# Two-layer trunk: top-k attention, convolution, pooling and expert mixture

A Trainium2 kernel in raw Bass, and a series of changes to it. Each change is traced through the code, then its result is given.

Each of the two layers normalizes rows, projects them in six column groups, and combines attention limited to top-k keys with a 31-tap convolution and a pooling branch before a routed expert stage. Weight pieces stream into `raw`; ScalarE's `hi` and VectorE's `lo` split each into two float32r parts, and PE accumulates three products of them in PSUM. The convolution has two halves in `acc`: for half 0 ScalarE writes tap 0, then scales shifted rows into the four `product` slots and Pool adds them, and VectorE adds the remaining half-0 taps and all of half 1. Attention runs as 32 units (four query blocks of eight heads) that pass between PE, VectorE and ScalarE, with convolution, pooling and weight splits placed at fixed unit steps. Many buffers share the columns of one `arena`, and explicit semaphore counts alone order the engines.

## The inputs

The reference program's inputs, by name, type and shape:

~~~text
x: float32 [1, 512, 1024]
norm1_g: float32 [2, 1024]
w_in: float32 [2, 1024, 2888]
pool_w: float32 [2, 4, 64, 64]
pool_scale: float32 [2, 256]
dw_w: float32 [2, 31, 256]
dw_b: float32 [2, 256]
conv_ln_g: float32 [2, 256]
conv_ln_b: float32 [2, 256]
pw_w: float32 [2, 256, 256]
pw_b: float32 [2, 256]
w_out: float32 [2, 1024, 1024]
norm2_g: float32 [2, 1024]
rg_w: float32 [2, 1024, 4]
rg_b: float32 [2, 4]
re_w: float32 [2, 1024, 16]
re_b: float32 [2, 16]
w_gate: float32 [2, 4, 4, 1024, 512]
w_up: float32 [2, 4, 4, 1024, 512]
w_down: float32 [2, 4, 4, 512, 1024]
final_g: float32 [1024]
~~~

## The kernel

This version passes the check below. Parts that the changes do not touch are left out, as marked.

~~~python
from contextlib import ExitStack
import numpy as np
import concourse.bass as bass
from concourse import mybir
F32 = mybir.dt.float32
F32R = mybir.dt.float32r
I32 = mybir.dt.int32
ALU = mybir.AluOpType
ACT = mybir.ActivationFunctionType
AX = mybir.AxisListType.X
P = 128
D = 1024
SEQ = 512
DEPTH = 2
TT = SEQ // P
DC = D // P
HEADS, HD = 8, 64
CHUNK = 64
TOPK = min(256, SEQ // 4)
ROUNDS = TOPK // 8
CW = 256
TAPS = 31
NG, NE, TOPE = 4, 4, 2
E = NG * NE
HID = 512
EPS = 1e-6
ATT_SCALE = float(HD) ** -0.5
IDX_SCALE = float(HD) ** -0.5 * float(HEADS) ** -0.5
NEG_INADM, NEG_TAKEN, NEG_TEST = -3.0e38, -3.4e38, -3.3e38
MASKED = -1.0e30
G_CONV, G_QI, G_KI, G_K, G_Q, G_V = range(6)
GROUPS = [(2376, 512), (1536, 512), (2048, 328), (512, 512), (0, 512), (1024, 512)]
PIECES_GROUP = 4
PIECES_IN = PIECES_GROUP * len(GROUPS)
PIECES_MIX = PIECES_IN + 8
PIECES_E = 12
PIECES_L = PIECES_MIX + E * PIECES_E
RAW = 12
SHARE = 6
RING_E = 2 * RAW
SPL = 4
EXTRA = (TOPE * SEQ - E) // P
TILES = E + EXTRA
KEYS = [P * (b + 1) for b in range(TT)]
SC_AT = [None, 0, 256, 640]
SCORES = 1152
UNITS = TT * HEADS
TAPS_A = 18
TAPS_V = 2 * TAPS - TAPS_A
OUT_SPLIT = (9, 16, 24, 26)
VECS = TAPS + 5
V_DWB, V_LNG, V_LNB, V_PWB, V_PSC = range(TAPS, TAPS + 5)
C_ID, C_TRI, C_ONE, C_IOTA = 0, 128, 256, 384
C_REV, C_TOK, C_PW, C_PH = 512, 516, 520, 522
C_N = C_PH + 32
A_HROW = 0
A_QT, A_KT = 0, 2048
A_V = 4096
A_KI = 6144
A_P = A_KI
A_HPAD = 7168
A_ACC = A_HPAD + 2 * 542
A_SQ = A_ACC + 1024
A_U = A_SQ + 1024
A_UT = A_U + 2 * 528
A_SC = A_UT + 2 * 528
A_MB0 = A_SC + SCORES
A_L = A_MB0 + 128
A_PT = A_L + 1024
A_O = A_PT + 1024
A_N = A_O + 512
A_Y = A_L
def trunk(nc, t, out):
    with ExitStack() as ctx:
        def sb(name, shape, dt=F32):
            return ctx.enter_context(nc.sbuf_tensor(name, shape, dt))
        def sem(name):
            return ctx.enter_context(nc.semaphore(name))
        arena = sb("arena", [P, A_N])
        x = sb("x_sb", [P, TT, D])
        a_hi = sb("a_hi", [P, DC, SEQ], F32R)
        a_lo = sb("a_lo", [P, DC, SEQ], F32R)
        raw = sb("raw", [P, RAW, 1024])
        w_hi = sb("w_hi", [P, SPL, 1024], F32R)
# ... lines 85 to 92 left out
        rb = sb("rb", [P, DEPTH, 20])
        chan = sb("chan", [P, DEPTH, 2, VECS])
        widx = sb("widx", [P, TT, HEADS])
        top8 = sb("top8", [P, 3, 8])
# ... lines 97 to 104 left out
        ps = ctx.enter_context(nc.psum_tensor("ps", [P, 8, 512], F32))
        h2d = [nc.dram_tensor(f"h2_rows{l}", (SEQ, D), F32, kind="Internal").ap() for l in range(DEPTH)]
        yd = nc.dram_tensor("y_rows", (TILES * P, D), F32, kind="Internal").ap()
        def ar(at, n, *dims):
            v = arena[:, at:at + n]
            if len(dims) == 2:
                return v.rearrange("p (a n) -> p a n", a=dims[0])
            return v
# ... lines 113 to 142 left out
        SIDE_MIX, SIDE_ROWS = 6, 10
        at = A_SC
        R = {}
# ... lines 146 to 212 left out
        def cnt(i, per, c):
            return c if i is None else i * per + c
# ... lines 215 to 222 left out
        def place(S, i, n, w=1024):
            if S is not main:
                slot = n % SPL
            else:
                slot = slot_of[n if i is None else n + 2 * RING_E]
            if slot >= RAW:
                return side[slot - RAW]
            return raw[:, slot, 0:w].rearrange("p (a n) -> p a n", a=2)
# ... lines 231 to 238 left out
        def load(sp, S, i, n, sources, w=1024):
# ... lines 240 to 248 left out
            for a, src in enumerate(sources):
                sp.dma_start(dst[:, a, :], src).then_inc(landed(S, i, n)[0], 16)
        def load_in(sp, l, n, g, j):
            c0, w = GROUPS[g]
            load(sp, main, None, n, [t["w_in"][l, (2 * j + a) * P:(2 * j + a + 1) * P, c0:c0 + w] for a in range(2)], 2 * w)
        def load_out(sp, l, n, j):
            load(sp, main, None, n, [t["w_out"][l, j * P:(j + 1) * P, a * 512:(a + 1) * 512] for a in range(2)])
        def load_gu(sp, S, l, i, n, e, c):
            load(sp, S, i, n, [t[w][bass.ds(e + l * E, 1), c * P:(c + 1) * P, :].rearrange("a p n -> (a p) n")
                               for w in ("w_gate", "w_up")])
        def load_down(sp, S, l, i, n, e, j):
            load(sp, S, i, n, [t["w_down"][bass.ds(e + l * E, 1), j * P:(j + 1) * P, a * 512:(a + 1) * 512]
                               .rearrange("a p n -> (a p) n") for a in range(2)])
        def split_slot(w_part, n, w):
            return w_part[:, n % SPL, 0:w].rearrange("p (a n) -> p a n", a=2)
        def hi(eng, S, i, n, w=1024):
            eng.wait_ge(*landed(S, i, n))
            if i is not None or n >= SPL:
                eng.wait_ge(S.w_used, cnt(i, RING_E, n - SPL + 1))
            nc.scalar.activation(split_slot(w_hi, n, w), place(S, i, n, w), ACT.Copy).then_inc(S.w_hi_set, 1)
        def lo(eng, S, i, n, w=1024):
            eng.wait_ge(S.w_hi_set, cnt(i, RING_E, n + 1))
            nc.vector.tensor_tensor(split_slot(w_lo, n, w), place(S, i, n, w), split_slot(w_hi, n, w).bitcast(F32),
                                    ALU.subtract).then_inc(S.w_lo_set, 1)
        def use(pe, S, i, n):
            pe.wait_ge(S.w_lo_set, cnt(i, RING_E, n + 1))
        def three(o, lh, ll, rh, rl, start, stop):
            nc.tensor.matmul(o, lh, rh, start=start, stop=False)
            nc.tensor.matmul(o, lh, rl, start=False, stop=False)
            return nc.tensor.matmul(o, ll, rh, start=False, stop=stop)
        def bank_ready(eng, l, g, m):
            banks = 3 if g == G_KI else 4
            if m == banks - 1:
                eng.wait_ge(w_used, l * PIECES_L + (g + 1) * PIECES_GROUP)
            else:
                eng.wait_ge(proj_ready, 17 * l + 3 * g - (g > G_KI) + m + 1)
# ... lines 285 to 300 left out
                def load_expert_piece(k):
                    e, c = ((k - 8) // PIECES_E, (k - 8) % PIECES_E) if k >= 8 else (-1, k)
                    if c < 8:
                        load_gu(sp, main, l, None, n + k, e + 1, c)
                    else:
                        load_down(sp, main, l, None, n + k, e, c - 8)
# ... lines 307 to 348 left out
        def _(pool):
            g = nc.gpsimd
            g.memset(warm[:], 1.0).then_inc(pads, 1)
            def gain_load(k):
                src = t["final_g"] if k == 2 * DEPTH else t["norm2_g" if k % 2 else "norm1_g"][k // 2]
                pool.dma_start(gain[:], src.partition_broadcast(P)).then_inc(gain_in, 16)
            gain_load(0)
            pool.dma_start(cst[:], t["shape_constants"]).then_inc(cst_in, 16)
            pool.dma_start(vrows[0:TAPS], t["dw_w"].rearrange("l k c -> k l c")).then_inc(chan_in, 16)
            for row, name in ((V_DWB, "dw_b"), (V_LNG, "conv_ln_g"), (V_LNB, "conv_ln_b"), (V_PWB, "pw_b"), (V_PSC, "pool_scale")):
                pool.dma_start(vrows[row:row + 1], t[name].unsqueeze(0)).then_inc(chan_in, 16)
            for v in (hpad[:, :, 0:30], u[:, :, 0:16], ut[:, :, 0:16], pbd[:], acc):
                g.memset(v, 0.0).then_inc(pads, 1)
            g.memset(mask[0], 0.0).then_inc(pads, 1)
# ... lines 363 to 371 left out
                for h in range(2):
                    pool.dma_start(pbd[h * 64:(h + 1) * 64, l, :, h * 64:(h + 1) * 64],
                                   t["pool_w"][l, h::2].rearrange("g c d -> c g d")).then_inc(pbd_in, 16)
            for j in range(EXTRA):
                pool.dma_start(yd[(E + j) * P:(E + j + 1) * P, :], acc.rearrange("p a n -> p (a n)")).then_inc(y_zero, 16)
            for l in range(DEPTH):
                if l:
                    pool.wait_ge(pw_ready, 2 * l)
                pool.dma_start(pw[:], t["pw_w"][l].rearrange("(c p) n -> p c n", p=P)).then_inc(pw_in, 16)
                for k in range(1, TAPS_A):
                    pool.wait_ge(conv_mul, TAPS_A * l + k + 1)
                    if k >= 2:
                        pool.wait_ge(conv_sum, (TAPS_A - 1) * l + k - 1)
                    g.tensor_tensor(acc[:, 0, :], acc[:, 0, :], product[:, k % 4, :], ALU.add).then_inc(conv_sum, 1)
                k = 2 * l + 1
                pool.wait_ge(hrow_set, 4 * k)
                gain_load(k)
                for tt in range(TT):
                    pool.wait_ge(hrow_set, 4 * k + tt + 1)
                    pool.dma_start(h2d[l][tt * P:(tt + 1) * P, :], hrow[:, tt, :]).then_inc(h2_stored, 16)
                gain_load(k + 1)
                pool.wait_ge(tab_set, l + 1)
                pool.wait_ge(h2_stored, 16 * TT * (l + 1))
                def gather(S, col, i, c):
                    if i is not None or c > 0:
                        pool.wait_ge(S.xt_ready, cnt(i, 4, 2 * c))
                    pool.indirect_dma_start(xg, None, h2d[l], bass.IndirectOffsetOnAxis(ap=tab[:, col:col + 1], axis=0)
                                            ).then_inc(S.xg_in, 16)
                def store(S, tile, i, c):
                    pool.wait_ge(S.y_set_a, cnt(i, 2, c))
                    pool.wait_ge(S.y_set_v, cnt(i, 2, c))
                    pool.dma_start(yd[tile * P:(tile + 1) * P, :], ysb).then_inc(S.y_stored, 16)
# ... lines 404 to 426 left out
        def _(pe):
            T = nc.tensor
            def norm_transposes(k):
                for tt in range(TT):
                    pe.wait_ge(hrow_set, 4 * k + tt + 1)
                    for c in range(DC):
                        if k % 2 and tt == 0:
                            pe.wait_ge(x_mixed, 8 * (k // 2) + c + 1)
                        mm = T.transpose(ps[:, c, tt * P:(tt + 1) * P], hrow[:, tt, c * P:(c + 1) * P], ident)
                        if tt == TT - 1:
                            mm.then_inc(ht_ready, 1)
            def project(l, g, banks):
                w = GROUPS[g][1]
                cols = [(0, 72), (72, P), (200, P)] if g == G_KI else [(m * P, P) for m in range(4)]
                n = l * PIECES_L + g * PIECES_GROUP
                for j in range(PIECES_GROUP):
                    use(pe, main, None, n + j)
                    if g == G_CONV:
                        pe.wait_ge(ht_lo, 16 * l + (4 if j == 0 else 2 * (j + 1)))
                    for a in range(2):
                        c = 2 * j + a
# ... lines 448 to 499 left out
            def tile_act(S, i, c):
                pe.wait_ge(S.act_set, cnt(i, 2, c + 1))
                for q in range(4):
                    mm = T.transpose(ps[:, 4, q * P:(q + 1) * P], act[:, q * P:(q + 1) * P], ident)
                mm.then_inc(S.at_ready, 1)
# ... lines 505 to 525 left out
            for l in range(DEPTH):
# ... lines 527 to 554 left out
                def turn_o(b):
                    pe.wait_ge(o_set, TT * l + b + 1)
                    if b:
                        pe.wait_ge(o_lo_set, TT * l + b)
                    for j in range(4):
                        mm = T.transpose(ps[:, 2, j * P:(j + 1) * P], osb[:, j * P:(j + 1) * P], ident)
                    mm.then_inc(ot_ready, 1)
                def other(s):
                    if s == 6:
                        pe.wait_ge(conv_tap, TAPS_V * (l + 1))
                        for m in range(2):
                            mm = T.matmul(ps[:, 3, :], ones, acc[:, m, :], start=(m == 0), stop=(m == 1))
                        mm.then_inc(mean_ready, 1)
                    if s == 10:
                        pe.wait_ge(ln_sq, 2 * (l + 1))
                        for m in range(2):
                            mm = T.matmul(ps[:, 3, :], ones, sq[:, m, :], start=(m == 0), stop=(m == 1))
                        mm.then_inc(var_ready, 1)
                    if s in (17, 20):
                        m = (17, 20).index(s)
                        if m == 0:
                            pe.wait_ge(ln_y, 2 * (l + 1))
                            pe.wait_ge(pw_in, 16 * (l + 1))
                        else:
                            pe.wait_ge(pw_lo, 2 * l + 1)
                        for c in range(2):
                            mm = T.matmul(ps[:, 3, :], pw[:, c, m * P:(m + 1) * P], sq[:, c, :], start=(c == 0), stop=(c == 1))
                        mm.then_inc(pw_ready, 1)
                    if s in (27, 30):
                        m = (27, 30).index(s)
                        if m == 0:
                            pe.wait_ge(pw_lo, 2 * (l + 1))
                            pe.wait_ge(pool_d, l + 1)
                            pe.wait_ge(pbd_in, 16 * 2 * DEPTH)
                        else:
                            pe.wait_ge(pool_lo, 2 * l + 1)
                        T.matmul(ps[:, 3, :], pbd[:, l, m, :], ut[:, m, 16:528], start=True, stop=True).then_inc(pool_ready, 1)
                for s in range(UNITS + 2):
# ... lines 593 to 608 left out
                    if s >= 2:
# ... lines 610 to 613 left out
                        pe.wait_ge(pt_set, UNITS * l + w + 1)
                        if h == 0 and b >= 2:
                            pe.wait_ge(o_set, TT * l + b - 1)
                        for kb in range(b + 1):
                            mm = T.matmul(ps[:, b % 2, h * HD:(h + 1) * HD], pT[:, w % 2, kb * P:(kb + 1) * P],
                                          v_sb[:, kb, h * HD:(h + 1) * HD], start=(kb == 0), stop=(kb == b))
                        mm.then_inc(pv_ready, 1)
                    if s >= 11 and (s - 11) % HEADS == 0:
                        turn_o((s - 11) // HEADS)
                turn_o(TT - 1)
                pe.wait_ge(pool_lo, 2 * (l + 1))
                pe.wait_ge(o_lo_set, TT * (l + 1))
                n = l * PIECES_L + PIECES_IN
                for j in range(8):
                    use(pe, main, None, n + j)
# ... lines 629 to 646 left out
                def step(i, e):
                    m = n + e * PIECES_E
                    tile_gu(main, i, te + e + 1, m, tx + e + 1)
                    tile_rows(main, i, tx + e + 2)
                    tile_down(main, i, te + e, m + 8)
                    tile_act(main, i, te + e + 1)
# ... lines 653 to 669 left out
        def _(sc):
            A = nc.scalar
# ... lines 672 to 684 left out
            def norm_hi(k):
                for c in range(DC):
                    sc.wait_ge(ht_ready, DC * k + c + 1)
                    A.activation(a_hi[:, c, :], ps[:, c, :], ACT.Copy).then_inc(ht_hi, 1)
            def tile_xt(S, i, c):
                for h in range(2):
                    sc.wait_ge(S.xt_ready, cnt(i, 4, 2 * c + h + 1))
                    A.activation(a_hi[:, 4 * h:4 * h + 4, 0:P], ps[:, 2 + h, :].rearrange("p (q n) -> p q n", q=4),
                                 ACT.Copy).then_inc(S.xt_hi, 1)
            def tile_silu(S, i, n):
                sc.wait_ge(S.w_used, cnt(i, RING_E, n + 8))
                A.activation(slu, ps[:, 0, :], ACT.Silu).then_inc(S.silu_set, 1)
            def tile_at(S, i, c):
                sc.wait_ge(S.at_ready, cnt(i, 2, c + 1))
                A.activation(a_hi[:, 0:4, P:2 * P], ps[:, 4, :].rearrange("p (q n) -> p q n", q=4),
                             ACT.Copy).then_inc(S.at_hi, 1)
            def tile_y(S, i, c, n):
                sc.wait_ge(S.w_used, cnt(i, RING_E, n + 4))
                if i is not None or c:
                    sc.wait_ge(S.y_stored, cnt(i, 32, 16 * c))
                A.activation(ysb[:, 0:512], ps[:, 5, :], ACT.Copy).then_inc(S.y_set_a, 1)
            for l in range(DEPTH):
                n0 = l * PIECES_L
                if l == 0:
                    sc.wait_ge(pads, 1)
                else:
                    for j in range(4):
                        hi(sc, main, None, n0 + j)
                norm_act(2 * l, (lambda tt: sc.wait_ge(x_in[tt], 16)) if l == 0 else
                         (lambda tt: sc.wait_ge(x_moe, 2 * TT * (l - 1) + 2 * (tt + 1))))
                if l == 0:
                    for j in range(4):
                        hi(sc, main, None, j)
                norm_hi(2 * l)
                for j in range(4, 8):
                    hi(sc, main, None, n0 + j)
                for m in range(2):
                    bank_ready(sc, l, G_CONV, 2 + m)
                    A.activation(lsb[:, m, :], ps[:, 2 + m, :], ACT.Sigmoid).then_inc(sig_set, 1)
                def taps(a, b):
                    for k in range(a, b):
                        src, w = hpad[:, 0, k:k + SEQ], chan[:, l, 0, k:k + 1]
                        if k == 0:
                            sc.wait_ge(glu_set, 2 * l + 1)
                            if l == 0:
                                sc.wait_ge(y_zero, 16 * EXTRA)
                            A.activation(acc[:, 0, :], src, ACT.Identity, scale=w,
                                         bias=chan[:, l, 0, V_DWB:V_DWB + 1]).then_inc(conv_mul, 1)
                        else:
                            if k >= 5:
                                sc.wait_ge(conv_sum, (TAPS_A - 1) * l + k - 4)
                            A.activation(product[:, k % 4, :], src, ACT.Copy, scale=w).then_inc(conv_mul, 1)
                for j in range(8, 12):
                    hi(sc, main, None, n0 + j, 2 * GROUPS[G_KI][1])
                    taps(4 * (j - 8), 4 * (j - 7))
                for m in range(4):
                    bank_ready(sc, l, G_QI, m)
                    A.copy(qiT[:, m, :], ps[:, 4 + m, :]).then_inc(qi_set, 1)
                bank_ready(sc, l, G_KI, 0)
                A.copy(kiT[0:64, :], ps[0:64, 0, :]).then_inc(ki_set, 1)
                A.copy(kiT[64:128, :], ps[0:64, 0, :]).then_inc(ki_set, 1)
                A.copy(wT[64:72, :], ps[64:72, 0, :]).then_inc(ki_set, 1)
                for m in range(2):
                    bank_ready(sc, l, G_KI, 1 + m)
                    A.copy(u[:, m, 16:528], ps[:, 1 + m, :]).then_inc(u_set, 1)
                sc.wait_ge(wt_ready, l + 1)
                A.activation(widx[:].rearrange("p t h -> p (t h)"), ps[:, 3, 0:TT * HEADS], ACT.Copy,
                             scale=IDX_SCALE).then_inc(widx_set, 1)
                sc.wait_ge(glu_set, 2 * (l + 1))
                for v in range(24):
                    b = v % 3 + 1
                    sc.wait_ge(dots_ready, 24 * l + v + 1)
                    if v >= 2:
                        sc.wait_ge(idx_acc, 24 * l + v - 1)
                    A.activation(lsb[:, v % 2, 0:KEYS[b]], ps[:, 4 + v % 4, 0:KEYS[b]], ACT.Relu).then_inc(relu_set, 1)
                    if 16 + v < TAPS_A:
                        taps(16 + v, 17 + v)
                    if v % 6 == 5:
                        hi(sc, main, None, n0 + 12 + v // 6)
                for j in range(16, 20):
                    hi(sc, main, None, n0 + j)
                for m in range(4):
                    bank_ready(sc, l, G_K, m)
                    A.copy(kT[:, m, :], ps[:, m, :]).then_inc(k_set, 1)
                for j in range(20, 24):
                    hi(sc, main, None, n0 + j)
                sc.wait_ge(conv_sum, (TAPS_A - 1) * (l + 1))
                for m in range(4):
                    bank_ready(sc, l, G_Q, m)
                    A.copy(qT[:, m, :], ps[:, 4 + m, :]).then_inc(q_set, 1)
                def o_hi(b):
                    sc.wait_ge(ot_ready, TT * l + b + 1)
                    A.activation(a_hi[:, 0:4, b * P:(b + 1) * P], ps[:, 2, :].rearrange("p (q n) -> p q n", q=4),
                                 ACT.Copy).then_inc(o_hi_set, 1)
                def other(s):
                    if s in OUT_SPLIT:
                        hi(sc, main, None, n0 + PIECES_IN + OUT_SPLIT.index(s))
                    if s == 8:
                        for m in range(2):
                            sc.wait_ge(ln_d, 2 * l + m + 1)
                            A.activation(sq[:, m, :], acc[:, m, :], ACT.Square).then_inc(ln_sq, 1)
                    if s == 12:
                        sc.wait_ge(ln_ms, l + 1)
                        A.activation(ln_t[:, 1, :], ln_t[:, 0, :], ACT.Sqrt).then_inc(ln_rms, 1)
                    if s == 15:
                        for m in range(2):
                            sc.wait_ge(ln_n, 2 * l + m + 1)
                            A.activation(sq[:, m, :], acc[:, m, :], ACT.Silu, scale=chan[:, l, m, V_LNG:V_LNG + 1],
                                         bias=chan[:, l, m, V_LNB:V_LNB + 1]).then_inc(ln_y, 1)
                    if s in (18, 21):
                        m = (18, 21).index(s)
                        sc.wait_ge(pw_ready, 2 * l + m + 1)
                        A.activation(a_hi[:, 6 + m, :], ps[:, 3, :], ACT.Identity,
                                     bias=chan[:, l, m, V_PWB:V_PWB + 1]).then_inc(pw_hi, 1)
                    if s in (28, 31):
                        m = (28, 31).index(s)
                        sc.wait_ge(pool_ready, 2 * l + m + 1)
                        A.activation(a_hi[:, 4 + m, :], ps[:, 3, :], ACT.Copy,
                                     scale=chan[:, l, m, V_PSC:V_PSC + 1]).then_inc(pool_hi, 1)
                for s in range(UNITS + 1):
                    if s < UNITS:
                        K = KEYS[s // HEADS]
# ... lines 807 to 815 left out
                    if s >= 1:
                        w = s - 1
                        K = KEYS[w // HEADS]
# ... lines 819 to 822 left out
                    other(s)
                    if s >= 12 and (s - 12) % HEADS == 0:
                        o_hi((s - 12) // HEADS)
                o_hi(TT - 1)
                for j in range(4, 12):
                    hi(sc, main, None, n0 + PIECES_IN + j)
                norm_act(2 * l + 1, lambda tt: sc.wait_ge(x_mixed, 8 * l + 2 * (tt + 1)))
                norm_hi(2 * l + 1)
                sc.wait_ge(rlog_ready, l + 1)
                A.copy(lgT[0:20, :], ps[0:20, 0, :]).then_inc(lgt_set, 1)
                for q in range(2):
                    sc.wait_ge(exp_in, 2 * l + q + 1)
                    A.activation((R["ge"], R["fe"])[q], (R["gd"], R["fx"])[q], ACT.Exp).then_inc(exp_out, 1)
                n = n0 + PIECES_MIX
                te, tx = E * l, (E + 1) * l
                tile_xt(main, None, tx)
                for k in range(4, 8):
                    hi(sc, main, None, n + k)
                tile_silu(main, None, n)
                tile_xt(main, None, tx + 1)
                for k in range(8, 12):
                    hi(sc, main, None, n + k)
                tile_at(main, None, te)
                n += 8
# ... lines 847 to 863 left out
                with sc.If(extra > 0):
                    sc.wait_ge(main.w_used, (l + 1) * PIECES_L)
                    sc.wait_ge(main.y_stored, 16 * E * (l + 1))
                    for j in range(EXTRA):
                        O = over[l]
                        tile_xt(O, None, j)
                        for k in range(8):
                            hi(sc, O, None, PIECES_E * j + k)
                        tile_silu(O, None, PIECES_E * j)
                        tile_at(O, None, j)
                        for k in range(8, 12):
                            hi(sc, O, None, PIECES_E * j + k)
                        tile_y(O, None, j, PIECES_E * j + 8)
                    sc.wait_ge(over[l].w_used, EXTRA * PIECES_E)
            norm_act(2 * DEPTH, lambda tt: sc.wait_ge(x_moe, 2 * TT * (DEPTH - 1) + 2 * (tt + 1)))
        @block.vector
        def _(ve):
            V = nc.vector
            steps = [0]
            def link(ins):
                steps[0] += 1
                ins.then_inc(dve_step, 1)
                ve.wait_ge(dve_step, steps[0])
# ... lines 887 to 901 left out
            def add_mixed(l, tt):
                for h in range(2):
                    if 2 * tt + h < 7:
                        ve.wait_ge(out_ready, 7 * l + 2 * tt + h + 1)
                    else:
                        ve.wait_ge(w_used, l * PIECES_L + PIECES_MIX)
                    xs = x[:, tt, h * 512:(h + 1) * 512]
                    V.tensor_tensor(xs, ps[:, 2 * tt + h, :], xs, ALU.add).then_inc(x_mixed, 1)
                ve.wait_ge(x_mixed, 8 * l + 2 * (tt + 1))
# ... lines 911 to 918 left out
            def norm_lo(k):
                for c in range(DC):
                    ve.wait_ge(ht_hi, DC * k + c + 1)
                    V.tensor_tensor(a_lo[:, c, :], ps[:, c, :], a_hi[:, c, :].bitcast(F32), ALU.subtract).then_inc(ht_lo, 1)
            def topk_round(l, r):
                for b in range(1, TT):
                    s = 6 * r + b - 1
                    if s >= 3:
                        ve.wait_ge(topk_step, 99 * l + s - 2)
                    V.max(top8[:, b - 1, :], mask[b]).then_inc(topk_step, 1)
                for b in range(1, TT):
                    ve.wait_ge(topk_step, 99 * l + 6 * r + 3 + b - 1 - 2)
                    V.match_replace(mask[b], top8[:, b - 1, :], mask[b], NEG_TAKEN).then_inc(topk_step, 1)
            def conv(l, q):
                m, k = (1, q) if q < TAPS else (0, q - TAPS + TAPS_A)
                src, w = hpad[:, m, k:k + SEQ], chan[:, l, m, k:k + 1]
                if q == 0:
                    ve.wait_ge(y_zero, 16 * EXTRA)
                    V.tensor_scalar(acc[:, 1, :], src, w, chan[:, l, 1, V_DWB:V_DWB + 1], ALU.mult, ALU.add
                                    ).then_inc(conv_tap, 1)
                else:
                    if q == TAPS:
                        ve.wait_ge(conv_sum, (TAPS_A - 1) * (l + 1))
                    ve.wait_ge(conv_tap, TAPS_V * l + q)
                    V.scalar_tensor_tensor(out=acc[:, m, :], in0=src, scalar=w, in1=acc[:, m, :],
                                           op0=ALU.mult, op1=ALU.add).then_inc(conv_tap, 1)
            def pooling(l, part):
                table = cst[:, C_PH:C_PH + 32].rearrange("p (m n) -> p m n", m=2)
                if part == 0:
                    ve.wait_ge(u_set, 2 * (l + 1))
                    link(V.tensor_tensor(ut[:, :, 16:528], u[:, :, 16:528], u[:, :, 15:527], ALU.add))
                if part == 1:
                    link(V.tensor_tensor(pl, ut[:, :, 16:528], ut[:, :, 14:526], ALU.add))
                if part == 2:
                    V.tensor_copy(ut[:, 1, 16:20], pl[:, 1, 0:4])
                    link(V.tensor_tensor(ut[:, 1, 20:528], pl[:, 1, 4:512], pl[:, 1, 0:508], ALU.add))
                if part == 3:
                    link(V.tensor_tensor(pl[64:128, 1, :], ut[64:128, 1, 16:528], ut[64:128, 1, 8:520], ALU.add))
                    V.tensor_tensor(head[0:64], ut[0:64, :, 16:32], table[0:64], ALU.mult)
                    link(V.tensor_tensor(head[64:128], pl[64:128, :, 0:16], table[64:128], ALU.mult))
                if part in (4, 5):
                    m = part - 4
                    for r, s in ((slice(0, 64), ut[0:64, m, 16:528]), (slice(64, 128), pl[64:128, m, :])):
                        ins = V.scalar_tensor_tensor(out=ut[r, m, 16:528], in0=s, scalar=cst[r, C_PW + m:C_PW + m + 1],
                                                     in1=u[r, m, 16:528], op0=ALU.mult, op1=ALU.subtract)
                    link(ins)
                if part == 6:
                    V.tensor_tensor(ut[:, :, 16:32], head, u[:, :, 16:32], ALU.subtract).then_inc(pool_d, 1)
            def route(l):
                def b4(a):
                    return a.unsqueeze(2).to_broadcast([P, TT, 4])
# ... lines 970 to 975 left out
                def first_of_largest(d, hot):
                    link(V.scalar_tensor_tensor(out=R["t4"], in0=d, scalar=0.0, in1=rev, op0=ALU.is_ge, op1=ALU.mult))
                    link(V.tensor_reduce(R["t1"], R["t4"], AX, ALU.max))
                    return V.tensor_tensor(hot, rev, b4(R["t1"]), ALU.is_equal)
# ... lines 980 to 1048 left out
            def tile_xt(S, i, c):
                for h in range(2):
                    ve.wait_ge(S.xt_hi, cnt(i, 4, 2 * c + h + 1))
                    V.tensor_tensor(a_lo[:, 4 * h:4 * h + 4, 0:P], ps[:, 2 + h, :].rearrange("p (q n) -> p q n", q=4),
                                    a_hi[:, 4 * h:4 * h + 4, 0:P].bitcast(F32), ALU.subtract).then_inc(S.xt_lo, 1)
            def tile_mul(S, i, c):
                ve.wait_ge(S.silu_set, cnt(i, 2, c + 1))
                V.tensor_tensor(act, ps[:, 1, :], slu, ALU.mult).then_inc(S.act_set, 1)
            def tile_at(S, i, c):
                ve.wait_ge(S.at_hi, cnt(i, 2, c + 1))
                V.tensor_tensor(a_lo[:, 0:4, P:2 * P], ps[:, 4, :].rearrange("p (q n) -> p q n", q=4),
                                a_hi[:, 0:4, P:2 * P].bitcast(F32), ALU.subtract).then_inc(S.at_lo, 1)
            def tile_y(S, i, c, n):
                ve.wait_ge(S.w_used, cnt(i, RING_E, n + 4))
                if i is not None or c:
                    ve.wait_ge(S.y_stored, cnt(i, 32, 16 * c))
                V.tensor_copy(ysb[:, 512:1024], ps[:, 6, :]).then_inc(S.y_set_v, 1)
            for l in range(DEPTH):
                n0 = l * PIECES_L
                if l:
                    for j in range(4):
                        lo(ve, main, None, n0 + j)
                norm_rows(2 * l, (lambda tt: add_experts(l - 1, tt)) if l else (lambda tt: None))
                if l == 0:
                    for j in range(2):
                        lo(ve, main, None, n0 + j)
                norm_lo(2 * l)
                if l == 0:
                    for j in range(2, 4):
                        lo(ve, main, None, n0 + j)
                for j in range(4, 8):
                    lo(ve, main, None, n0 + j)
                if l == 0:
                    ve.wait_ge(chan_t, 1)
                    V.tensor_copy(chan[:].rearrange("p l h v -> p (l h v)"), ps[:, 4, 0:4 * VECS]).then_inc(chan_set, 1)
                    ve.wait_ge(pads, 8)
                for m in range(2):
                    ve.wait_ge(sig_set, 2 * l + m + 1)
                    V.tensor_tensor(hpad[:, m, 30:542], ps[:, m, :], lsb[:, m, :], ALU.mult).then_inc(glu_set, 1)
                ve.wait_ge(glu_set, 2 * (l + 1))
                if l == 0:
                    ve.wait_ge(chan_set, 1)
                    ve.wait_ge(rout_in, 16 * (2 + 2 * DEPTH))
                    link(V.tensor_copy(rw_hi[:], rw[:]))
                    V.tensor_tensor(rw_lo[:], rw[:], rw_hi[:].bitcast(F32), ALU.subtract).then_inc(rw_split, 1)
                tap = 0
                for j in range(8, 12):
                    for k in range(7):
                        conv(l, tap)
                        tap += 1
                    lo(ve, main, None, n0 + j, 2 * GROUPS[G_KI][1])
                while tap < TAPS:
                    conv(l, tap)
                    tap += 1
                ve.wait_ge(widx_set, l + 1)
                for v in range(24):
                    h, b = v // 3, v % 3 + 1
                    ve.wait_ge(relu_set, 24 * l + v + 1)
                    src, w = lsb[:, v % 2, 0:KEYS[b]], widx[:, b, h:h + 1]
                    if h == 0:
                        V.tensor_scalar(mask[b], src, w, None, ALU.mult).then_inc(idx_acc, 1)
                    else:
                        ve.wait_ge(idx_acc, 24 * l + v - 2)
                        V.scalar_tensor_tensor(out=mask[b], in0=src, scalar=w, in1=mask[b],
                                               op0=ALU.mult, op1=ALU.add).then_inc(idx_acc, 1)
                    if v % 6 == 5:
                        lo(ve, main, None, n0 + 12 + v // 6)
                ve.wait_ge(idx_acc, 24 * (l + 1))
                for b in range(1, TT):
                    V.memset(mask[b][0:CHUNK, KEYS[b] - CHUNK:KEYS[b]], NEG_INADM).then_inc(inadm_set, 1)
                ve.wait_ge(inadm_set, 3 * (l + 1))
                for r in range(ROUNDS):
                    if r < 12 and r % 3 != 2:
                        lo(ve, main, None, n0 + 16 + r // 3 * 2 + r % 3)
                    topk_round(l, r)
                for b in range(1, TT):
                    ve.wait_ge(topk_step, 99 * l + 96 - 2 + b - 1)
                    V.tensor_scalar(mask[b], mask[b], NEG_TEST, MASKED, ALU.is_gt, ALU.mult).then_inc(topk_step, 1)
                def o_lo(b):
                    ve.wait_ge(o_hi_set, TT * l + b + 1)
                    V.tensor_tensor(a_lo[:, 0:4, b * P:(b + 1) * P], ps[:, 2, :].rearrange("p (q n) -> p q n", q=4),
                                    a_hi[:, 0:4, b * P:(b + 1) * P].bitcast(F32), ALU.subtract).then_inc(o_lo_set, 1)
                def o_rows(b):
                    ve.wait_ge(pv_ready, UNITS * l + 8 * b + 8)
                    link(V.reciprocal(rinv[:], stat[:, 2, 8 * b:8 * b + 8]))
                    if b:
                        ve.wait_ge(ot_ready, TT * l + b)
                    V.tensor_tensor(osb.rearrange("p (h d) -> p h d", h=HEADS), ps[:, b % 2, :].rearrange("p (h d) -> p h d", h=HEADS),
                                    rinv[:].unsqueeze(2).to_broadcast([P, HEADS, HD]), ALU.mult).then_inc(o_set, 1)
                def other(s):
                    if s in OUT_SPLIT:
                        lo(ve, main, None, n0 + PIECES_IN + OUT_SPLIT.index(s))
                    if s == 7:
                        ve.wait_ge(mean_ready, l + 1)
                        for m in range(2):
                            V.scalar_tensor_tensor(out=acc[:, m, :], in0=ps[:, 3, :], scalar=-1.0 / CW, in1=acc[:, m, :],
                                                   op0=ALU.mult, op1=ALU.add).then_inc(ln_d, 1)
                    if s == 11:
                        ve.wait_ge(var_ready, l + 1)
                        V.tensor_scalar(ln_t[:, 0, :], ps[:, 3, :], 1.0 / CW, EPS, ALU.mult, ALU.add).then_inc(ln_ms, 1)
                    if s == 13:
                        ve.wait_ge(ln_rms, l + 1)
                        V.reciprocal(ln_t[:, 0, 0:256], ln_t[:, 1, 0:256])
                    if s == 14:
                        link(V.reciprocal(ln_t[:, 0, 256:512], ln_t[:, 1, 256:512]))
                        for m in range(2):
                            V.tensor_tensor(acc[:, m, :], acc[:, m, :], ln_t[:, 0, :], ALU.mult).then_inc(ln_n, 1)
                    if s in (19, 22):
                        m = (19, 22).index(s)
                        ve.wait_ge(pw_hi, 2 * l + m + 1)
                        V.scalar_tensor_tensor(out=a_lo[:, 6 + m, :], in0=ps[:, 3, :], scalar=chan[:, l, m, V_PWB:V_PWB + 1],
                                               in1=a_hi[:, 6 + m, :].bitcast(F32), op0=ALU.add, op1=ALU.subtract).then_inc(pw_lo, 1)
                    if s in (29, 32):
                        m = (29, 32).index(s)
                        ve.wait_ge(pool_hi, 2 * l + m + 1)
                        V.scalar_tensor_tensor(out=a_lo[:, 4 + m, :], in0=ps[:, 3, :], scalar=chan[:, l, m, V_PSC:V_PSC + 1],
                                               in1=a_hi[:, 4 + m, :].bitcast(F32), op0=ALU.mult, op1=ALU.subtract).then_inc(pool_lo, 1)
                for s in range(UNITS):
                    b = s // HEADS
                    if s == HEADS:
                        ve.wait_ge(topk_step, 99 * (l + 1))
                    ve.wait_ge(qk_ready, UNITS * l + s + 1)
                    if s >= 2:
                        ve.wait_ge(exp_set, UNITS * l + s - 1)
                    V.tensor_tensor_reduce(lsb[:, s % 2, 0:KEYS[b]], ps[:, 4 + s % 2, 0:KEYS[b]], mask[b], 1.0, -3.0e38,
                                           ALU.add, ALU.max, stat[:, 0, s:s + 1]).then_inc(logit_set, 1)
                    ve.wait_ge(logit_set, UNITS * l + s + 1)
                    V.tensor_scalar(stat[:, 1, s:s + 1], stat[:, 0, s:s + 1], -ATT_SCALE, None, ALU.mult).then_inc(negmax_set, 1)
                    while 1 <= s and tap < TAPS_V:
                        conv(l, tap)
                        tap += 1
                        if (tap - TAPS) % 3 == 0:
                            break
                    if s >= 10 and (s - 10) % HEADS == 0:
                        o_rows((s - 10) // HEADS)
                    if s >= 13 and (s - 13) % HEADS == 0:
                        o_lo((s - 13) // HEADS)
                    other(s)
                    if 15 <= s < 25 and s not in (19, 22):
                        pooling(l, s - 15 - (s > 19) - (s > 22))
                o_rows(TT - 1)
                other(UNITS)
                o_lo(TT - 1)
                for j in range(4, 12):
                    lo(ve, main, None, n0 + PIECES_IN + j)
                norm_rows(2 * l + 1, lambda tt: add_mixed(l, tt))
                norm_lo(2 * l + 1)
                route(l)
                n = n0 + PIECES_MIX
                te, tx = E * l, (E + 1) * l
                tile_xt(main, None, tx)
                for k in range(4, 8):
                    lo(ve, main, None, n + k)
                tile_mul(main, None, te)
                tile_xt(main, None, tx + 1)
                for k in range(8, 12):
                    lo(ve, main, None, n + k)
                tile_at(main, None, te)
                n += 8
                def step(i, e):
                    m = n + e * PIECES_E
                    for k in range(4, 12):
                        lo(ve, main, i, m + k)
                    tile_mul(main, i, te + e + 1)
                    tile_xt(main, i, tx + e + 2)
                    for k in range(12, 16):
                        lo(ve, main, i, m + k)
                    tile_at(main, i, te + e + 1)
                    tile_y(main, i, te + e, m + 8)
# ... lines 1218 to 1224 left out
                with ve.If(extra > 0):
                    ve.wait_ge(main.w_used, (l + 1) * PIECES_L)
                    ve.wait_ge(main.y_stored, 16 * E * (l + 1))
                    for j in range(EXTRA):
                        O = over[l]
                        tile_xt(O, None, j)
                        for k in range(8):
                            lo(ve, O, None, PIECES_E * j + k)
                        tile_mul(O, None, j)
                        tile_at(O, None, j)
                        for k in range(8, 12):
                            lo(ve, O, None, PIECES_E * j + k)
                        tile_y(O, None, j, PIECES_E * j + 8)
            norm_rows(2 * DEPTH, lambda tt: add_experts(DEPTH - 1, tt))
_INS = ["x", "norm1_g", "w_in", "pool_w", "pool_scale", "dw_w", "dw_b", "conv_ln_g", "conv_ln_b", "pw_w", "pw_b",
# ... lines 1240 to 1253 left out
def kernel(**inputs):
# ... lines 1255 to 1258 left out
    for name in _INS + ["shape_constants"]:
        a = np.ascontiguousarray(shape_constants() if name == "shape_constants" else inputs[name])
        arrays[f"in_{name}"] = a
        t[name] = nc.dram_tensor(f"in_{name}", a.shape, mybir.dt.from_np(a.dtype), kind="ExternalInput").ap()
    for name in ("w_gate", "w_up", "w_down"):
        t[name] = t[name].rearrange("l g e a b -> (l g e) a b")
    out = nc.dram_tensor("out_0", (1, SEQ, D), F32, kind="ExternalOutput").ap()
# ... lines 1266 to 1269 left out
~~~

## The check

Each version is built for the chip and then run in the instruction-level simulator with its race detector on. The run must end, and the outputs must be finite and agree with the reference within bounds. A version can fail by a data race (a PSUM bank conflict among them), a semaphore race, a deadlock, NaN or inf, wrong values, a read of memory that it has not written, or a refusal by the build. The simulator fills memory that was never written with NaN and refuses most reads of bytes that still belong to an earlier tile.

## Change 1, to the kernel above

This one passes the check and is taken as given; some later changes start from it.

~~~diff
--- before.py
+++ after.py
@@ -777,8 +777,9 @@
                     A.activation(a_hi[:, 0:4, b * P:(b + 1) * P], ps[:, 2, :].rearrange("p (q n) -> p q n", q=4),
                                  ACT.Copy).then_inc(o_hi_set, 1)
                 def other(s):
-                    if s in OUT_SPLIT:
-                        hi(sc, main, None, n0 + PIECES_IN + OUT_SPLIT.index(s))
+                    if s == 1:
+                        for j in range(4):
+                            hi(sc, main, None, n0 + PIECES_IN + j)
                     if s == 8:
                         for m in range(2):
                             sc.wait_ge(ln_d, 2 * l + m + 1)
~~~

## Change 2, on top of change 1

~~~diff
--- before.py
+++ after.py
@@ -45,9 +45,6 @@
 SC_AT = [None, 0, 256, 640]
 SCORES = 1152
 UNITS = TT * HEADS
-TAPS_A = 18
-TAPS_V = 2 * TAPS - TAPS_A
-OUT_SPLIT = (9, 16, 24, 26)
 VECS = TAPS + 5
 V_DWB, V_LNG, V_LNB, V_PWB, V_PSC = range(TAPS, TAPS + 5)
 C_ID, C_TRI, C_ONE, C_IOTA = 0, 128, 256, 384
@@ -378,10 +375,10 @@
                 if l:
                     pool.wait_ge(pw_ready, 2 * l)
                 pool.dma_start(pw[:], t["pw_w"][l].rearrange("(c p) n -> p c n", p=P)).then_inc(pw_in, 16)
-                for k in range(1, TAPS_A):
-                    pool.wait_ge(conv_mul, TAPS_A * l + k + 1)
+                for k in range(1, TAPS):
+                    pool.wait_ge(conv_mul, TAPS * l + k + 1)
                     if k >= 2:
-                        pool.wait_ge(conv_sum, (TAPS_A - 1) * l + k - 1)
+                        pool.wait_ge(conv_sum, (TAPS - 1) * l + k - 1)
                     g.tensor_tensor(acc[:, 0, :], acc[:, 0, :], product[:, k % 4, :], ALU.add).then_inc(conv_sum, 1)
                 k = 2 * l + 1
                 pool.wait_ge(hrow_set, 4 * k)
@@ -561,7 +558,8 @@
                     mm.then_inc(ot_ready, 1)
                 def other(s):
                     if s == 6:
-                        pe.wait_ge(conv_tap, TAPS_V * (l + 1))
+                        pe.wait_ge(conv_sum, (TAPS - 1) * (l + 1))
+                        pe.wait_ge(conv_tap, TAPS * (l + 1))
                         for m in range(2):
                             mm = T.matmul(ps[:, 3, :], ones, acc[:, m, :], start=(m == 0), stop=(m == 1))
                         mm.then_inc(mean_ready, 1)
@@ -732,14 +730,15 @@
                                          bias=chan[:, l, 0, V_DWB:V_DWB + 1]).then_inc(conv_mul, 1)
                         else:
                             if k >= 5:
-                                sc.wait_ge(conv_sum, (TAPS_A - 1) * l + k - 4)
+                                sc.wait_ge(conv_sum, (TAPS - 1) * l + k - 4)
                             A.activation(product[:, k % 4, :], src, ACT.Copy, scale=w).then_inc(conv_mul, 1)
                 for j in range(8, 12):
                     hi(sc, main, None, n0 + j, 2 * GROUPS[G_KI][1])
-                    taps(4 * (j - 8), 4 * (j - 7))
+                    taps(5 * (j - 8), 5 * (j - 7))
                 for m in range(4):
                     bank_ready(sc, l, G_QI, m)
                     A.copy(qiT[:, m, :], ps[:, 4 + m, :]).then_inc(qi_set, 1)
+                taps(20, TAPS)
                 bank_ready(sc, l, G_KI, 0)
                 A.copy(kiT[0:64, :], ps[0:64, 0, :]).then_inc(ki_set, 1)
                 A.copy(kiT[64:128, :], ps[0:64, 0, :]).then_inc(ki_set, 1)
@@ -757,8 +756,6 @@
                     if v >= 2:
                         sc.wait_ge(idx_acc, 24 * l + v - 1)
                     A.activation(lsb[:, v % 2, 0:KEYS[b]], ps[:, 4 + v % 4, 0:KEYS[b]], ACT.Relu).then_inc(relu_set, 1)
-                    if 16 + v < TAPS_A:
-                        taps(16 + v, 17 + v)
                     if v % 6 == 5:
                         hi(sc, main, None, n0 + 12 + v // 6)
                 for j in range(16, 20):
@@ -768,7 +765,7 @@
                     A.copy(kT[:, m, :], ps[:, m, :]).then_inc(k_set, 1)
                 for j in range(20, 24):
                     hi(sc, main, None, n0 + j)
-                sc.wait_ge(conv_sum, (TAPS_A - 1) * (l + 1))
+                sc.wait_ge(conv_sum, (TAPS - 1) * (l + 1))
                 for m in range(4):
                     bank_ready(sc, l, G_Q, m)
                     A.copy(qT[:, m, :], ps[:, 4 + m, :]).then_inc(q_set, 1)
@@ -930,18 +927,15 @@
                 for b in range(1, TT):
                     ve.wait_ge(topk_step, 99 * l + 6 * r + 3 + b - 1 - 2)
                     V.match_replace(mask[b], top8[:, b - 1, :], mask[b], NEG_TAKEN).then_inc(topk_step, 1)
-            def conv(l, q):
-                m, k = (1, q) if q < TAPS else (0, q - TAPS + TAPS_A)
-                src, w = hpad[:, m, k:k + SEQ], chan[:, l, m, k:k + 1]
-                if q == 0:
+            def conv(l, k):
+                src, w = hpad[:, 1, k:k + SEQ], chan[:, l, 1, k:k + 1]
+                if k == 0:
                     ve.wait_ge(y_zero, 16 * EXTRA)
                     V.tensor_scalar(acc[:, 1, :], src, w, chan[:, l, 1, V_DWB:V_DWB + 1], ALU.mult, ALU.add
                                     ).then_inc(conv_tap, 1)
                 else:
-                    if q == TAPS:
-                        ve.wait_ge(conv_sum, (TAPS_A - 1) * (l + 1))
-                    ve.wait_ge(conv_tap, TAPS_V * l + q)
-                    V.scalar_tensor_tensor(out=acc[:, m, :], in0=src, scalar=w, in1=acc[:, m, :],
+                    ve.wait_ge(conv_tap, TAPS * l + k)
+                    V.scalar_tensor_tensor(out=acc[:, 1, :], in0=src, scalar=w, in1=acc[:, 1, :],
                                            op0=ALU.mult, op1=ALU.add).then_inc(conv_tap, 1)
             def pooling(l, part):
                 table = cst[:, C_PH:C_PH + 32].rearrange("p (m n) -> p m n", m=2)
@@ -1098,9 +1092,8 @@
                         conv(l, tap)
                         tap += 1
                     lo(ve, main, None, n0 + j, 2 * GROUPS[G_KI][1])
-                while tap < TAPS:
-                    conv(l, tap)
-                    tap += 1
+                for k in range(tap, TAPS):
+                    conv(l, k)
                 ve.wait_ge(widx_set, l + 1)
                 for v in range(24):
                     h, b = v // 3, v % 3 + 1
@@ -1137,8 +1130,9 @@
                     V.tensor_tensor(osb.rearrange("p (h d) -> p h d", h=HEADS), ps[:, b % 2, :].rearrange("p (h d) -> p h d", h=HEADS),
                                     rinv[:].unsqueeze(2).to_broadcast([P, HEADS, HD]), ALU.mult).then_inc(o_set, 1)
                 def other(s):
-                    if s in OUT_SPLIT:
-                        lo(ve, main, None, n0 + PIECES_IN + OUT_SPLIT.index(s))
+                    if s == 1:
+                        for j in range(4):
+                            lo(ve, main, None, n0 + PIECES_IN + j)
                     if s == 7:
                         ve.wait_ge(mean_ready, l + 1)
                         for m in range(2):
@@ -1175,11 +1169,6 @@
                                            ALU.add, ALU.max, stat[:, 0, s:s + 1]).then_inc(logit_set, 1)
                     ve.wait_ge(logit_set, UNITS * l + s + 1)
                     V.tensor_scalar(stat[:, 1, s:s + 1], stat[:, 0, s:s + 1], -ATT_SCALE, None, ALU.mult).then_inc(negmax_set, 1)
-                    while 1 <= s and tap < TAPS_V:
-                        conv(l, tap)
-                        tap += 1
-                        if (tap - TAPS) % 3 == 0:
-                            break
                     if s >= 10 and (s - 10) % HEADS == 0:
                         o_rows((s - 10) // HEADS)
                     if s >= 13 and (s - 13) % HEADS == 0:
~~~

All 31 taps of convolution half 0 go to ScalarE and Pool, VectorE keeps only half 1, and VectorE's four output-piece `lo` splits move to `s == 1`. Two things are to be checked: whether every `conv_mul`, `conv_sum` and `conv_tap` threshold matches the increments made per layer, and whether PE's `mean_ready` matmuls read `acc` only after both halves hold all their taps.

Per layer ScalarE issues taps 0 to 19 for j = 8 to 11, then `taps(20, TAPS)`: 31 `conv_mul` increments. Pool adds k = 1 to 30, so `conv_sum` rises by 30; each add waits for `TAPS * l + k + 1` and, from k = 2 on, for the add before it. A tap with k of 5 or more waits for add k - 4, the last reader of slot `k % 4`, and the wait before the `qT` copies asks for all 30. VectorE issues 28 taps in the j loop and three in `for k in range(tap, TAPS)`: 31 `conv_tap` increments, each tap after tap 0 waiting for its predecessor. Every threshold matches.

At `s == 6` PE waits for 30 and 31 times `l + 1`. Add 30 itself waited for all 31 `conv_mul` increments, so both halves are complete when read.

The four `lo` calls wait on `hi` calls in ScalarE's own step 1. VectorE has by then issued `negmax_set` for units 0 and 1, and the pieces those `hi` calls need used, 20 to 23, were split during the top-k rounds.

Verdict: it passes the check.

Result: the version passed the check.

## Change 3, on top of change 2

~~~diff
--- before.py
+++ after.py
@@ -765,7 +765,6 @@
                     A.copy(kT[:, m, :], ps[:, m, :]).then_inc(k_set, 1)
                 for j in range(20, 24):
                     hi(sc, main, None, n0 + j)
-                sc.wait_ge(conv_sum, (TAPS - 1) * (l + 1))
                 for m in range(4):
                     bank_ready(sc, l, G_Q, m)
                     A.copy(qT[:, m, :], ps[:, 4 + m, :]).then_inc(q_set, 1)
~~~

ScalarE no longer waits for the layer's full `conv_sum` count before copying the `G_Q` banks into `qT`. Two things are to be checked: whether Pool's last reads of `product` are ordered before the `qT` copies wherever the two share arena bytes, and whether PE's `conv_sum` wait at `s == 6` orders Pool's final add before the reads of `acc[:, 0, :]`.

The four slots of `product[:, k % 4, :]` together span 2,048 columns. `arena`, `x`, `a_hi`, `a_lo`, `raw`, `w_hi` and an equal `w_lo` take 49,020 of the roughly 53,248 float32 columns that the Trainium skill's SBUF page leaves usable; `gain`, `cst`, `pw` and `pbd` take 2,602 more, so `product` has no tensor of its own, and the arena is where such buffers share columns. `qT` holds arena columns 0 to 2,047 (`A_QT, A_KT = 0, 2048`). The deleted wait stood directly before the `qT` copies, where ScalarE touches no `acc`: it kept Pool's `product` reads ahead of that overwrite.

What remains on ScalarE is tap 30's wait, `conv_sum` at 30 * l + 26. Adds 27 to 30 are uncovered, and add 28 reads slot 0. `bank_ready(sc, l, G_Q, 0)` counts projections, not adds. The copy into `qT[:, 0, :]` can therefore write while add 28 still reads.

PE's wait at `s == 6` asks for all 30 adds, so `acc[:, 0, :]` is complete for the mean matmuls. It sits in the attention loop, behind the copies, and leaves `product` unprotected.

Verdict: it fails with a data race.

Result: the version failed with a data race.

~~~text
RaceCondition: Single-core race (core 0)
WRITE(arena) without proper synchronization with prior op READ(arena) which is Pool instruction #67, but this WRITE is only synchronized with Pool instructions through #65.
Prior Instruction I-2488 :  PL TensorTensor wait:S[conv_sum]>=27 out=[dt.float32@arena_set+8252:[[16252, 128], [1, 512]]] in=[dt.float32@arena_set+8252:[[16252, 128], [1, 512]], dt.float32@arena_set:[[16252, 128], [1, 512]]] op=AluOpType.add  update:S[conv_sum]++1
Current Instruction I-8468 : ACT TensorCopy wait:S[proj_ready]>=12 out=[dt.float32@arena_set:[[16252, 128], [1, 512]]] in=[dt.float32@ps_set+2048:[[4096, 128], [1, 512]]]  update:S[q_set]++1
~~~

## Change 4, on top of change 1

~~~diff
--- before.py
+++ after.py
@@ -768,7 +768,6 @@
                     A.copy(kT[:, m, :], ps[:, m, :]).then_inc(k_set, 1)
                 for j in range(20, 24):
                     hi(sc, main, None, n0 + j)
-                sc.wait_ge(conv_sum, (TAPS_A - 1) * (l + 1))
                 for m in range(4):
                     bank_ready(sc, l, G_Q, m)
                     A.copy(qT[:, m, :], ps[:, 4 + m, :]).then_inc(q_set, 1)
~~~

ScalarE's wait for `(TAPS_A - 1) * (l + 1)` on `conv_sum`, which stood before the `qT` copies, is deleted. Two things are to be checked: whether VectorE's `conv_sum` wait at `q == TAPS` orders Pool's adds before VectorE's updates of `acc[:, 0, :]`, and whether Pool's reads of `product` are ordered before the `qT` copies wherever the two share arena bytes.

Pool makes 17 adds per layer into `acc[:, 0, :]`, k = 1 to 17. VectorE's first update of that half is q = 31, where `if q == TAPS:` waits for `(TAPS_A - 1) * (l + 1)`, all 17. Later half-0 taps follow it through `conv_tap`, so the accumulator is ordered.

`product` and `qT` are each four 512-column slots, and `qT` starts at arena column 0. The deleted wait stood after the `kT` copies and directly before the `qT` copies, where ScalarE reads no `acc`; what it held back was the overwrite of bytes that Pool reads as `product`. ScalarE's last remaining wait on these adds is tap 17's, in the index loop at v = 1: `conv_sum` at 17 * l + 13. That leaves adds 14 to 17 uncovered, and add 16 reads slot 0.

`bank_ready(sc, l, G_Q, 0)` waits on `proj_ready`, a count of projections. VectorE's q = 31 runs inside the attention units, which use `qT`, so it comes too late. The copy into `qT[:, 0, :]` and add 16's read are unordered.

Verdict: it fails with a data race.

Result: the version failed with a data race.

~~~text
RaceCondition: Single-core race (core 0)
WRITE(arena) without proper synchronization with prior op READ(arena) which is Pool instruction #55, but this WRITE is only synchronized with Pool instructions through #52.
Prior Instruction I-2452 :  PL TensorTensor wait:S[conv_sum]>=15 out=[dt.float32@arena_set+8252:[[16252, 128], [1, 512]]] in=[dt.float32@arena_set+8252:[[16252, 128], [1, 512]], dt.float32@arena_set:[[16252, 128], [1, 512]]] op=AluOpType.add  update:S[conv_sum]++1
Current Instruction I-8362 : ACT TensorCopy wait:S[proj_ready]>=12 out=[dt.float32@arena_set:[[16252, 128], [1, 512]]] in=[dt.float32@ps_set+2048:[[4096, 128], [1, 512]]]  update:S[q_set]++1
~~~
